# Transformer layer: two gated FFNs, MLA plus mLSTM mixer, gated embedding step

A Trainium2 kernel in raw Bass, and a series of changes to it. Each change is traced through the code, then its result is given.

The kernel carries a 512-token, 1024-feature state through a gated FFN, a mixer with an MLA and a two-directional mLSTM branch, a second gated FFN and a gated per-layer embedding. Weights stream as 195 numbered chunks through a ring of four `w_raw` slots: SP loads a chunk, ACT makes `w_hi`, DVE makes the remainder `w_lo`, and the PE forms three products from the pairs. The counts `w_loaded`, `w_hi_done`, `w_lo_done` and `w_used` order that ring, while `Boundary` signals order the norms between stages. Eight PSUM banks and an SBUF arena with fixed offsets are reused from stage to stage. Every dependency between engines, and several within one engine, rests on an explicit `then_inc` and `wait_ge`.

## The inputs

The reference program's inputs, by name, type and shape:

~~~text
x: float32 [1, 512, 1024]
p: float32 [1, 1, 512, 256]
positions: int32 [1, 512]
ffn1_pre_norm: float32 [1, 1024]
ffn1_post_norm: float32 [1, 1024]
ffn1_w_gate: float32 [1, 1024, 2816]
ffn1_w_up: float32 [1, 1024, 2816]
ffn1_w_down: float32 [1, 2816, 1024]
mix_pre_norm: float32 [1, 1024]
mix_post_norm: float32 [1, 1024]
w_in: float32 [1, 1024, 4144]
mla_q_norm: float32 [1, 256]
mla_kv_norm: float32 [1, 256]
mla_w_uq: float32 [1, 256, 768]
mla_w_uk: float32 [1, 256, 512]
mla_w_uv: float32 [1, 256, 512]
ml_conv_w: float32 [1, 5, 512]
ml_conv_b: float32 [1, 512]
ml_i_bias: float32 [1, 2, 4]
ml_f_bias: float32 [1, 2, 4]
ml_head_norm: float32 [1, 512]
w_branch_mla: float32 [1, 512, 1024]
w_branch_ml: float32 [1, 512, 1024]
w_out: float32 [1, 1024, 1024]
ffn2_pre_norm: float32 [1, 1024]
ffn2_post_norm: float32 [1, 1024]
ffn2_w_gate: float32 [1, 1024, 2816]
ffn2_w_up: float32 [1, 1024, 2816]
ffn2_w_down: float32 [1, 2816, 1024]
ple_pre_norm: float32 [1, 1024]
ple_post_norm: float32 [1, 1024]
ple_w_proj: float32 [1, 256, 1024]
ple_w_gate: float32 [1, 1024, 1024]
~~~

## The kernel

This version passes the check below. Parts that the changes do not touch are left out, as marked.

~~~python
from contextlib import ExitStack
import numpy as np
import concourse.bass as bass
from concourse import mybir
ALU = mybir.AluOpType
ACT = mybir.ActivationFunctionType
AX = mybir.AxisListType
F32 = mybir.dt.float32
F32R = mybir.dt.float32r
I32 = mybir.dt.int32
P = 128
S = 512
D = 1024
KD = D // P
TB = S // P
F = 2816
KF = F // P
PLE = 256
EPS = 1e-6
RANK = 256
HEADS, NOPE, ROPE, VDIM = 8, 64, 32, 64
MLH, MLQK, MLV = 4, 64, 128
CONV = 5
BIG = 1e30
SCALE = float((NOPE + ROPE) ** -0.5)
RING = 4
CH = 1024
C_KV, C_KR = RANK, 2 * RANK
C_MQ = C_KR + ROPE
C_MK = C_MQ + MLH * MLQK
C_MV = C_MK + MLH * MLQK
C_I = C_MV + MLH * MLV
C_F = C_I + 2 * MLH
C_MO = C_F + 2 * MLH
C_G = C_MO + MLH * MLV
UP1 = 0
UPN = 4 * (F // 256)
DN1 = UP1 + UPN
CQ = DN1 + KF
SPC = CQ + 4
MQK = SPC + 1
UQ = MQK + 4
UK = UQ + 2
UV = UK + 1
GAC = UV + 1
BA = GAC + 8
MV = BA + 4
MO = MV + 4
GBC = MO + 4
BB = GBC + 8
WO = BB + 4
UP2 = WO + 8
DN2 = UP2 + UPN
EP = DN2 + KF
PG = EP + 2
CHUNKS = PG + 8
VEC_ROWS = [("ffn1_pre_norm", 8), ("ffn1_post_norm", 8), ("mix_pre_norm", 8), ("mix_post_norm", 8),
            ("ffn2_pre_norm", 8), ("ffn2_post_norm", 8), ("ple_pre_norm", 8), ("ple_post_norm", 8),
            ("mla_q_norm", 2), ("mla_kv_norm", 2), ("ml_conv_b", 4), ("ml_conv_w", 4 * CONV)]
VEC = {}
NVEC = 0
for _name, _rows in VEC_ROWS:
    VEC[_name] = NVEC
    NVEC += _rows
YBANK = [4, 5, 6, 7, 0, 1, 2, 3]
R1_BANK, HSTAT_BANK, R2_BANK = 0, 2, 3
def loaded_totals():
    dmas = {SPC: 5, UQ: 6, UQ + 1: 6}
    slot, out = [0] * RING, []
    for n in range(CHUNKS):
        slot[n % RING] += 16 * dmas.get(n, 1)
        out.append(slot[n % RING])
    return out
LOADED = loaded_totals()
def program(nc, w, const, out):
    ctx = ExitStack()
    with ctx:
        block_build(nc, w, const, out, ctx)
def block_build(nc, w, const, out, ctx):
    cursor = [(nc.sbuf_base + 63) // 64 * 64]
    def at(name, shape, dt, offset):
        return nc.alloc_sbuf_tensor_at(name, shape, dt, offset=offset)
    def sb(name, shape, dt=F32):
        n = int(np.prod(shape[1:])) * 4
        t = at(name, shape, dt, cursor[0])
        cursor[0] += (n + 31) // 32 * 32
        return t
# ... lines 88 to 101 left out
    KB = 1024
    assert A0 + 97 * KB <= nc.sbuf_usable_end, (A0, nc.sbuf_usable_end)
    def ar(name, shape, kb, dt=F32):
        return at(name, shape, dt, A0 + int(kb * KB))
# ... lines 106 to 115 left out
    CS = ar("CS", [P, S], 88)
# ... lines 117 to 119 left out
    Q = ar("Q", [P, HEADS, S], 16.5)
    K = ar("K", [P, HEADS, S], 32.5)
# ... lines 122 to 125 left out
    O = ar("O", [P, TB, S], 64.5)
    PT = ar("PT", [P, 2, S], 72.5)
# ... lines 128 to 131 left out
    oT_lo = ar("oT_lo", [P, 4, S], 24.5, F32R)
    gates_b = ar("gates_b", [P, 8, S], 32.5)
    V = ar("V", [P, TB, S], 48.5)
    og = ar("og", [P, TB, S], 56.5)
    HS = ar("HS", [P, TB, S], 64.5)
    K_tm = ar("K_tm", [P, TB, 256], 72.5)
    C = ar("C", [P, 2, 2, P], 84.5)
    maskbig = ar("maskbig", [P, 2, P], 86.5)
    Mrows = ar("Mrows", [P, S], 88)
    headnorm = ar("headnorm", [P, S], 94)
    cx = ar("cx", [P, 2, TB, 4, 8], 96)
    e_sb = ar("e_sb", [P, KD, S], 20)
    p_tm = [ar("p_tm0", [P, 2, PLE], 88), ar("p_tm1", [P, 2, PLE], 94)]
    pT_hi = ar("pT_hi", [P, 2, S], 40, F32R)
    pT_lo = ar("pT_lo", [P, 2, S], 44, F32R)
    o_sb = ar("o_sb", [P, TB, D], 50)
    B = [ctx.enter_context(nc.psum_tensor(f"bank{i}", [P, S], F32)) for i in range(8)]
    used = [0]
    def scol(n):
        a = used[0]
        used[0] += n
        assert used[0] <= 320
        return small[:, a:a + n]
    nw = [scol(16) for _ in range(4)]
    r1c = scol(4)
# ... lines 157 to 173 left out
    def sem(name):
        return ctx.enter_context(nc.semaphore(name))
# ... lines 176 to 184 left out
        def __init__(self, prefix):
            super().__init__()
            self.prefix = prefix
        def __missing__(self, name):
            self[name] = sem(f"{self.prefix}_{name}")
            return self[name]
    class Boundary:
        signals = Signals("boundary")
        PER = {"y_ready": (8, 7, 0, 7, 0), "ysq_dve": (0, 4, 4, 4, 0), "ysq_act": (0, 4, 4, 4, 8),
# ... lines 194 to 197 left out
        def __init__(self, n):
            self.n = n
        def __getitem__(self, name):
            return self.signals[name]
        def wait(self, eng, name, value):
            eng.wait_ge(self.signals[name], sum(self.PER[name][:self.n]) + value)
    bs = [Boundary(n) for n in range(5)]
    def three(o, ws, a_hi, a_lo, start, stop):
        whi, wlo = ws
        nc.tensor.matmul(o, whi, a_hi, start=start, stop=False)
        nc.tensor.matmul(o, whi, a_lo, start=False, stop=False)
        return nc.tensor.matmul(o, wlo, a_hi, start=False, stop=stop)
    def three_tm(o, ws, a_hi, a_lo, start, stop):
        whi, wlo = ws
        nc.tensor.matmul(o, a_hi, whi, start=start, stop=False)
        nc.tensor.matmul(o, a_hi, wlo, start=False, stop=False)
        return nc.tensor.matmul(o, a_lo, whi, start=False, stop=stop)
    def wv(n, a, b):
        s = n % RING
        return w_hi[:, s, a:b], w_lo[:, s, a:b]
# ... lines 218 to 225 left out
    def split_lo(dve, n, it=0):
        if n >= CHUNKS:
            return
        s = n % RING
        dve.wait_ge(w_hi_done, n + 1 + 4 * it)
        nc.vector.tensor_tensor(w_lo[:, s, :], w_raw[:, s, :], w_hi[:, s, :].bitcast(F32),
                                ALU.subtract).then_inc(w_lo_done, 1)
    hi_next, lo_next = [0], [0]
    def hi_upto(act, n):
        while hi_next[0] <= min(n, CHUNKS - 1):
            split_hi(act, hi_next[0])
            hi_next[0] += 1
    def lo_upto(dve, n):
        while lo_next[0] <= min(n, CHUNKS - 1):
            split_lo(dve, lo_next[0])
            lo_next[0] += 1
    def act_after(act, n):
        hi_upto(act, n + 3)
        act.wait_ge(w_used, n + 1)
    def dve_after(dve, n):
        lo_upto(dve, n + 3)
        dve.wait_ge(w_used, n + 1)
    dn, an, pn = [0], [0], [0]
    def dlink(dve, ins):
        dn[0] += 1
        ins.then_inc(dve_step, 1)
        dve.wait_ge(dve_step, dn[0])
    def alink(act, ins):
        an[0] += 1
        ins.then_inc(act_step, 1)
        act.wait_ge(act_step, an[0])
    def plink(pool, ins):
        pn[0] += 1
        ins.then_inc(pool_step, 1)
        pool.wait_ge(pool_step, pn[0])
    def rsqrt(dve, dst, src, n, inv):
        x, y, t, u = (a[:, 0:n] for a in nw)
        dlink(dve, nc.vector.tensor_scalar(x, src, inv, EPS, ALU.mult, ALU.add))
# ... lines 264 to 273 left out
    def col(name, m):
        c = VEC[name] + m
        return cols[:, c:c + 1]
    def bcast_rows(o, c, last_only=True):
        for tb in range(TB):
            last = nc.tensor.matmul(o[:, tb * P:(tb + 1) * P], c[:, tb:tb + 1].broadcast_to([P, P]), ident[:],
                                    start=True, stop=True)
        return last
    def token_sums(o, src):
        for tb in range(TB):
            last = nc.tensor.matmul(o[:, tb:tb + 1], src[:, tb * P:(tb + 1) * P], ones[:, 0:1], start=True, stop=True)
        return last
    def boundary_pe(pe, n, filler=None):
        b = bs[n]
        for p in range(KD):
            b.wait(pe, "ysq_act" if p % 2 == 0 else "ysq_dve", p // 2 + 1)
            for tb in range(TB):
                last = nc.tensor.matmul(B[YBANK[0]][:, tb:tb + 1], scratch[:, p % 4, tb * P:(tb + 1) * P],
                                        ones[:, 0:1], start=(p == 0 and tb == 0), stop=(p == KD - 1),
                                        skip_group_check=True)
            last.then_inc(b["y_sum"], 1)
        if filler:
            filler(0)
        b.wait(pe, "r1_ready", 1)
        bcast_rows(B[R1_BANK], r1c).then_inc(b["r1b_ready"], 1)
        if filler:
            filler(1)
    def y_tile(n, dve_side, eng, p, ready, src):
        b = bs[n]
        ready(eng, p)
        if p >= 4:
            b.wait(eng, "y_sum", p - 3)
        if dve_side:
            dlink(eng, nc.vector.tensor_copy(ys[:, p, :], src(p)))
# ... lines 308 to 311 left out
    def post_norm_dve(dve, n, post):
        b = bs[n]
        b.wait(dve, "y_sum", KD)
        rsqrt(dve, r1c, B[YBANK[0]][:, 0:TB], TB, 1.0 / D).then_inc(b["r1_ready"], 1)
        b.wait(dve, "r1b_ready", 1)
    def h_tile_dve(dve, n, m, post):
        b = bs[n]
        t = tbuf[:, m % 2, :]
        dlink(dve, nc.vector.scalar_tensor_tensor(t, ys[:, m, :], post(m), B[R1_BANK][:], ALU.mult, ALU.mult))
        nc.vector.tensor_tensor(h[:, m, :], h[:, m, :], t, ALU.add).then_inc(b["h_ready"], 1)
    def v_lo_dve(dve, n, m, pre):
        b = bs[n]
        b.wait(dve, "vhi_ready", m + 1)
        b.wait(dve, "h_ready", m + 1)
        nc.vector.scalar_tensor_tensor(v_lo[:, m, :], h[:, m, :], pre(m), v_hi[:, m, :].bitcast(F32),
                                       ALU.mult, ALU.subtract).then_inc(b["v_ready"], 1)
    def boundary_dve(dve, n, post, pre):
        post_norm_dve(dve, n, post)
        for m in range(KD):
            h_tile_dve(dve, n, m, post)
            if m >= 1:
                v_lo_dve(dve, n, m - 1, pre)
        v_lo_dve(dve, n, KD - 1, pre)
    def v_tiles_act(act, n, pre):
        b = bs[n]
        for m in range(KD):
            b.wait(act, "h_ready", m + 1)
            nc.scalar.activation(v_hi[:, m, :], h[:, m, :], ACT.Copy, scale=pre(m)).then_inc(b["vhi_ready"], 1)
            if m >= 4:
                b.wait(act, "h_acc", m - 3)
            nc.scalar.activation(scratch[:, m % 4, :], h[:, m, :], ACT.Square).then_inc(b["hsq_ready"], 1)
    def h_squares_pool(pool, n):
        b = bs[n]
        for m in range(KD):
            b.wait(pool, "hsq_ready", m + 1)
            if m == 0:
                nc.gpsimd.tensor_copy(sqacc[:], scratch[:, 0, :]).then_inc(b["h_acc"], 1)
            else:
                b.wait(pool, "h_acc", m)
                nc.gpsimd.tensor_tensor(sqacc[:], sqacc[:], scratch[:, m % 4, :], ALU.add).then_inc(b["h_acc"], 1)
    def lead_pe(pe, n, N):
        b = bs[n]
        for j in range(4):
            pe.wait_ge(w_lo_done, N + j + 1)
            for kk in range(4):
                k = 4 * (j % 2) + kk
                if j < 2:
                    b.wait(pe, "v_ready", max(k + 1, 2))
                for f in range(2):
                    c = kk * 256 + f * P
                    last = three(B[4 + 2 * (j // 2) + f][:], wv(N + j, c, c + P), v_hi[:, k, :], v_lo[:, k, :],
                                 k == 0, k == KD - 1)
            last.then_inc(w_used, 1)
            if j == 2:
                b.wait(pe, "h_acc", KD)
                token_sums(B[HSTAT_BANK], sqacc).then_inc(b["h2_ready"], 1)
        b.wait(pe, "r2_ready", 1)
        bcast_rows(B[R2_BANK], rc).then_inc(b["r2b_ready"], 1)
    def lead_dve(dve, n, N):
        b = bs[n]
        lo_upto(dve, N + 4)
        b.wait(dve, "h2_ready", 1)
        rsqrt(dve, rc, B[HSTAT_BANK][:, 0:TB], TB, 1.0 / D).then_inc(b["r2_ready"], 1)
        lo_upto(dve, N + 5)
        b.wait(dve, "r2b_ready", 1)
        nc.vector.tensor_copy(r_b[:], B[R2_BANK][:]).then_inc(b["rb_ready"], 1)
        b.wait(dve, "rb_ready", 1)
    def lead_act(act, n, N):
        hi_upto(act, N + 5)
    def ffn(n, N, DN, wg, wu, wd):
        gate0, silu0 = sem(f"f{n}_gate0"), sem(f"f{n}_silu0")
        gate_scaled, silu_done = sem(f"f{n}_gate_scaled"), sem(f"f{n}_silu_done")
        silu_r, prod_done = sem(f"f{n}_silu_r"), sem(f"f{n}_prod_done")
        phi, prod_ready = sem(f"f{n}_phi"), sem(f"f{n}_prod_ready")
        NI = F // 256
        yb = bs[n + 1]
        def sp_load(sp, i, j):
            m = N + j
            src = (wg if j < 2 else wu)[0, (j % 2) * 512:(j % 2) * 512 + 512, bass.ds(i * 256, 256)]
            sp.dma_start(w_raw[:, m % RING, :].rearrange("p (k c) -> p k c", k=4),
                         src.rearrange("(k p) c -> p k c", p=P)).then_inc(w_loaded[m % RING], 16)
        def sp_prog(sp):
            for j in range(4):
                if N + j >= RING:
                    sp.wait_ge(w_lo_done, N + j - RING + 1)
                sp_load(sp, 0, j)
            with sp.Fori(1, NI) as i:
                for j in range(4):
                    sp.wait_ge(w_lo_done, 4 * i + (N + j - RING + 1))
                    sp_load(sp, i, j)
            def down(k, j):
                m = DN + j
                sp.wait_ge(w_lo_done, k + (DN - RING + 1))
                sp.dma_start(w_raw[:, m % RING, :], wd[0, bass.ds(k * P, P), :]).then_inc(w_loaded[m % RING], 16)
            with sp.Fori(0, KF // 4) as i:
                for j in range(4):
                    down(4 * i + j, j)
            for j in range(KF // 4 * 4, KF):
                down(j, j)
        def pe_prog(pe):
            lead_pe(pe, n, N)
            bs[n].wait(pe, "rb_ready", 1)
            with pe.Fori(1, NI) as i:
                for j in range(4):
                    pe.wait_ge(w_lo_done, 4 * i + (N + j + 1))
                    if j == 0:
                        pe.wait_ge(gate_scaled, 2 * i)
                    if j == 2:
                        pe.wait_ge(prod_done, 2 * i)
                    for kk in range(4):
                        k = 4 * (j % 2) + kk
                        for f in range(2):
                            c = kk * 256 + f * P
                            last = three(B[2 * (j // 2) + f][:], wv(N + j, c, c + P), v_hi[:, k, :], v_lo[:, k, :],
                                         k == 0, k == KD - 1)
                    last.then_inc(w_used, 1)
            def down(k, j, first=False, final=False):
                pe.wait_ge(w_lo_done, k + (DN + 1))
                ph = prod_hi[:, k, :] if isinstance(k, int) else prod_hi[:, bass.ds(k, 1), :].rearrange("p a s -> p (a s)")
                pl = prod_lo[:, k, :] if isinstance(k, int) else prod_lo[:, bass.ds(k, 1), :].rearrange("p a s -> p (a s)")
                for m in range(KD):
                    if first and m == 4:
                        pe.wait_ge(gate_scaled, 2 * NI)
                    if first and m == 6:
                        pe.wait_ge(prod_done, 2 * NI)
                    last = three(B[YBANK[m]][:], wv(DN + j, m * P, (m + 1) * P), ph, pl, first, final)
                    if final and m < KD - 1:
                        last.then_inc(yb["y_ready"], 1)
                last.then_inc(w_used, 1)
            pe.wait_ge(prod_ready, 2 * (NI - 1))
            for k in range(4):
                down(k, k, first=(k == 0))
            with pe.Fori(1, KF // 4) as i:
                for j in range(4):
                    down(4 * i + j, j)
            pe.wait_ge(prod_ready, 2 * NI)
            for k in range(KF // 4 * 4, KF):
                down(k, k, final=(k == KF - 1))
# ... lines 450 to 490 left out
        def silu_act(act, i, first):
            for f in range(2):
                act.wait_ge(gate0 if first else gate_scaled, (f + 1) if first else 2 * i + (f + 1))
                nc.scalar.activation(scratch[:, f, :], scratch[:, f, :], ACT.Silu).then_inc(silu0 if first else silu_done, 1)
        def phi_act(act, i, first):
            for f in range(2):
                act.wait_ge(prod_done, 2 * i + (f + 1))
                o = prod_hi[:, 2 * i + f, :] if first else prod_hi[:, bass.ds(2 * i + f, 1), :].rearrange("p a s -> p (a s)")
                nc.scalar.activation(o, scratch[:, 2 + f, :], ACT.Copy).then_inc(phi, 1)
# ... lines 500 to 515 left out
        def y_wait(eng, p):
            if p < KD - 1:
                yb.wait(eng, "y_ready", p + 1)
            else:
                eng.wait_ge(w_used, DN + KF)
        return sp_prog, pe_prog, dve_prog, act_prog, y_wait
    f1 = ffn(0, UP1, DN1, w["ffn1_w_gate"], w["ffn1_w_up"], w["ffn1_w_down"])
    f2 = ffn(2, UP2, DN2, w["ffn2_w_gate"], w["ffn2_w_up"], w["ffn2_w_down"])
    def half_post(a):
        return lambda m: halfpost[:, 8 * a + m:8 * a + m + 1]
    def gain(name):
        return lambda m: col(name, m)
    def ybank(p):
        return B[YBANK[p]][:]
    ms = Signals("mix")
    w_in = w["w_in"]
    def sp_chunk(sp, n, pieces):
        if n >= RING:
            sp.wait_ge(w_lo_done, n - RING + 1)
        for dst, src in pieces:
            sp.dma_start(dst, src).then_inc(w_loaded[n % RING], 16)
    def raw(n):
        return w_raw[:, n % RING, :]
    def cols4(sp, n, wt, half, c0):
        sp_chunk(sp, n, [(raw(n).rearrange("p (k c) -> p k c", k=4),
                          wt[0, half * 512:half * 512 + 512, c0:c0 + 256].rearrange("(k p) c -> p k c", p=P))])
    def cols2(sp, n, wt, r0, c0):
        sp_chunk(sp, n, [(raw(n).rearrange("p (k c) -> p k c", k=2),
                          wt[0, r0:r0 + 256, c0:c0 + 512].rearrange("(k p) c -> p k c", p=P))])
    def mixer_sp(sp):
        for j in range(4):
            cols4(sp, CQ + j, w_in, j % 2, 256 * (j // 2))
        r = raw(SPC).rearrange("p (k c) -> p k c", k=KD)
        wk = w_in[0].rearrange("(k p) c -> p k c", p=P)
        sp_chunk(sp, SPC, [(r[:, :, 64:96], wk[:, :, C_KR:C_KR + 32]),
                           (r[:, :, 96:112], wk[:, :, C_KR + 16:C_KR + 32]),
                           (r[:, :, 112:128], wk[:, :, C_KR:C_KR + 16]),
                           (r[:, :, 0:8], wk[:, :, C_I:C_I + 8]),
                           (r[:, :, 32:40], wk[:, :, C_F:C_F + 8])])
        for j in range(4):
            cols4(sp, MQK + j, w_in, j % 2, C_MQ + 256 * (j // 2))
        for j in range(2):
            r = raw(UQ + j).rearrange("p (k h c) -> p k h c", k=2, h=4)
            q4 = w["mla_w_uq"][0].rearrange("(k p) (h c) -> p k h c", p=P, c=NOPE + ROPE)
            pcs = []
            s = (UQ + j) % RING
            sp.wait_ge(w_lo_done, UQ + j - RING + 1)
            for dst0, c0, c1 in ((0, 0, 96), (96, 80, 96), (112, 64, 80)):
                for k in range(2):
                    pcs.append((r[:, k, :, dst0:dst0 + c1 - c0], q4[:, k, 4 * j:4 * j + 4, c0:c1]))
            for dst, src in pcs:
                sp.dma_start(dst, src).then_inc(w_loaded[s], 16)
        cols2(sp, UK, w["mla_w_uk"], 0, 0)
        cols2(sp, UV, w["mla_w_uv"], 0, 0)
        for j in range(8):
            cols4(sp, GAC + j, w_in, j % 2, C_G + 256 * (j // 2))
        for j in range(4):
            cols4(sp, BA + j, w["w_branch_mla"], 0, 256 * j)
        for j in range(4):
            cols2(sp, MV + j, w_in, 256 * j, C_MV)
        for j in range(4):
            cols2(sp, MO + j, w_in, 256 * j, C_MO)
        for j in range(8):
            cols4(sp, GBC + j, w_in, j % 2, C_G + D + 256 * (j // 2))
        for j in range(4):
            cols4(sp, BB + j, w["w_branch_ml"], 0, 256 * j)
        for j in range(8):
            cols4(sp, WO + j, w["w_out"], j % 2, 256 * (j // 2))
    MQB = [1, 2, 3, 4]
    QB = [7, 0, 1, 2]
    KVB = [3, 4, 7, 0]
    VB = [1, 2, 3, 4]
    def fm_pair(pe, n, half, banks, a_hi, a_lo, ktiles):
        pe.wait_ge(w_lo_done, n + 1)
        for kk in range(4):
            k = 4 * half + kk
            for f in range(2):
                c = kk * 256 + f * P
                last = three(B[banks[f]][:], wv(n, c, c + P), a_hi[:, k, :], a_lo[:, k, :], k == 0, k == ktiles - 1)
        last.then_inc(w_used, 1)
    def q_padded(hh, c):
        return (mqk if hh % 2 == 0 else tbuf)[:, hh // 2, c * P:(c + 1) * P]
    def mixer_pe(pe):
        lead_pe(pe, 1, CQ)
        pe.wait_ge(w_lo_done, SPC + 1)
        for k in range(KD):
            last = three(B[0][:], wv(SPC, k * P, (k + 1) * P), v_hi[:, k, :], v_lo[:, k, :], k == 0, k == KD - 1)
        last.then_inc(w_used, 1)
        bs[1].wait(pe, "rb_ready", 1)
        fm_pair(pe, MQK, 0, MQB[0:2], v_hi, v_lo, KD)
        pe.wait_ge(ms["cq_sq"], 4)
        for g in range(2):
            for tb in range(TB):
                for f in range(2):
# ... lines 610 to 664 left out
        for hd in range(HEADS + 1):
            for b in range(TB):
                if hd < HEADS:
# ... lines 668 to 670 left out
                    nc.tensor.matmul(B[2 + s % 3][:], Q[:, hd, b * P:(b + 1) * P], K[:, hd, :], start=True,
                                     stop=True).then_inc(ms["scores"], 1)
                if hd >= 1:
                    t = 4 * (hd - 1) + b
# ... lines 675 to 696 left out
        MVB = [2, 3, 4, 7]
# ... lines 698 to 717 left out
        for d in range(2):
            pe.wait_ge(ms["rows"], d + 1)
            for c in range(TB):
                last = nc.tensor.transpose(B[2 + d][:, c * P:(c + 1) * P], scratch[:, d, c * P:(c + 1) * P], ident[:])
# ... lines 722 to 736 left out
        def mb(u):
            d, c = units[u]
            if u >= 1:
                pe.wait_ge(ms["Ebig"], 4 * u)
                pe.wait_ge(ms["Sm"], u)
            for hh in range(MLH):
                r = 32 * d + 4 * d + hh
                last = nc.tensor.matmul(B[2][:, hh * P:(hh + 1) * P],
                                        ident[32 * d:32 * d + 8, r:r + 1].broadcast_to([8, P]),
                                        Mrows[32 * d:32 * d + 8, c * P:(c + 1) * P], start=True, stop=True)
            last.then_inc(ms["Mb"], 1)
            for hh in range(MLH):
                last = nc.tensor.matmul(B[7][:, hh * P:(hh + 1) * P], mqk[:, 2 + hh // 2, c * P:(c + 1) * P],
                                        q_padded(hh, c), start=True, stop=True)
            last.then_inc(ms["QK"], 1)
        pe.wait_ge(ms["q_split"], 6)
        mb(0)
        for u in range(8):
            d, c = units[u]
            if u % 2 == 0:
                if u >= 2:
                    pe.wait_ge(ms["gb"], u)
            fm_pair(pe, GBC + u, u % 2, [0, 1], v_hi, v_lo, KD)
            if u < 7:
                mb(u + 1)
            first, final = u < 2, u >= 6
            pe.wait_ge(ms["Sm"], u + 1)
            if not final:
                pe.wait_ge(ms["Kp"], u + 1)
            if u >= 1:
                pe.wait_ge(ms["den"], u)
                pe.wait_ge(ms["Cnew"], 6 * min(u, 6))
            for hh in range(MLH):
                nc.tensor.matmul(B[3][:, hh * P:(hh + 1) * P], scratch[:, u % 2, hh * P:(hh + 1) * P],
                                 V[:, c, hh * P:(hh + 1) * P], start=True, stop=True)
                last = nc.tensor.matmul(B[6][:, 64 + hh:65 + hh], scratch[:, u % 2, hh * P:(hh + 1) * P], ones[:, 0:1],
                                        start=True, stop=True)
            if not first:
                for hh in range(MLH):
                    pr, q = hh // 2, q_padded(hh, c)
                    nc.tensor.matmul(B[4][:, hh * P:(hh + 1) * P], q, C[:, d, pr, :], start=True, stop=True)
                    last = nc.tensor.matmul(B[6][:, 68 + hh:69 + hh], q, nstate[:, 2 * d + pr:2 * d + pr + 1],
                                            start=True, stop=True)
            kp = [sqacc[:, 256 * (u % 2) + P * pr:256 * (u % 2) + P * (pr + 1)] for pr in range(2)]
            if not final:
                for pr in range(2):
                    last = nc.tensor.matmul(B[6][:, 72 + pr:73 + pr], kp[pr], ones[:, 0:1], start=True, stop=True)
            last.then_inc(ms["num"], 1)
            if not final:
                for pr in range(2):
                    last = nc.tensor.matmul(B[5][:, 256 * pr:256 * pr + 256], kp[pr], V[:, c, 256 * pr:256 * pr + 256],
                                            start=True, stop=True)
                last.then_inc(ms["Cps"], 1)
        pe.wait_ge(ms["hn"], 16)
# ... lines 791 to 804 left out
        for g in range(4):
            for half in range(2):
                if g == 0:
                    pe.wait_ge(ms["mixed"], 4 * (half + 1))
                fm_pair(pe, WO + 2 * g + half, half, [YBANK[2 * g], YBANK[2 * g + 1]], v_hi, v_lo, KD)
    UNITS = [(0, 0), (1, 3), (0, 1), (1, 2), (0, 2), (1, 1), (0, 3), (1, 0)]
    def conv_tile(dve, ct):
        o = mqk[:, ct, :]
        wc = VEC["ml_conv_w"]
# ... lines 814 to 824 left out
    def v4(ap):
        return ap.rearrange("p (a b) -> p a b", a=4)
    def mixer_dve(dve):
# ... lines 828 to 859 left out
        for ct in range(4):
            dve_after(dve, MQK + 1 + 2 * (ct // 2))
            nc.vector.tensor_tensor(conv_in[:, ct, 2:S + 2], B[MQB[ct]][:], r_b[:], ALU.mult).then_inc(ms["conv_in"], 1)
        dve.wait_ge(ms["rkb_ready"], 1)
        rkb = scratch[:, 3, :]
# ... lines 865 to 882 left out
        def ga_out(g):
            dve_after(dve, GAC + 2 * g + 1)
            for f in range(2):
                nc.vector.tensor_tensor(gates_a[:, 2 * g + f, :], B[f][:], r_b[:], ALU.mult).then_inc(ms["ga"], 1)
# ... lines 887 to 920 left out
        for d in range(2):
            def rv(ap):
                return ap if d == 0 else ap[:, ::-1]
            RQ = scratch[:, d, :]
# ... lines 925 to 967 left out
        def gb_out(g):
            dve_after(dve, GBC + 2 * g + 1)
            for f in range(2):
                nc.vector.tensor_tensor(gates_b[:, 2 * g + f, :], B[f][:], r_b[:], ALU.mult).then_inc(ms["gb"], 1)
        ebig(0)
        for u in range(8):
# ... lines 974 to 1000 left out
            if u < 6:
                dve.wait_ge(ms["Cps"], u + 1)
                for hh in range(MLH):
# ... lines 1004 to 1008 left out
                    else:
                        dc = decb[b0:b0 + 64, 8 * d + 2 * c + pr:8 * d + 2 * c + pr + 1]
                        nc.vector.scalar_tensor_tensor(st, st, dc, src, ALU.mult, ALU.add).then_inc(ms["Cnew"], 1)
                for pr in range(2):
                    st = nstate[:, 2 * d + pr:2 * d + pr + 1]
                    if u < 2:
                        nc.vector.tensor_copy(st, B[6][:, 72 + pr:73 + pr]).then_inc(ms["Cnew"], 1)
                    else:
                        dc = decb[:, 8 * d + 2 * c + pr:8 * d + 2 * c + pr + 1]
# ... lines 1018 to 1021 left out
        dve.wait_ge(ms["hn_sq"], 16)
        dve.wait_ge(ms["og"], TB)
        dlink(dve, rsqrt(dve, hrs, hsq, 16, 1.0 / MLV))
        for tb in range(TB):
# ... lines 1026 to 1035 left out
        def mix_lo(m):
            dve.wait_ge(ms["mixhi"], m + 1)
            nc.vector.tensor_tensor(v_lo[:, m, :], gates_b[:, m, :], v_hi[:, m, :].bitcast(F32),
                                    ALU.subtract).then_inc(ms["mixed"], 1)
# ... lines 1040 to 1052 left out
    def mixer_act(act):
        lead_act(act, 1, CQ)
        bs[1].wait(act, "h_acc", KD)
        for t in range(4):
            hi_upto(act, CQ + 4 + 2 * (t // 2))
# ... lines 1058 to 1090 left out
        for ct in range(4):
            act.wait_ge(ms["conv_done"], ct + 1)
            nc.scalar.activation(mqk[:, ct, :], mqk[:, ct, :], ACT.Silu,
                                 bias=col("ml_conv_b", ct)).then_inc(ms["mqk_done"], 1)
        act_after(act, MV + 3)
        for tb in range(TB):
# ... lines 1097 to 1104 left out
        for d in range(2):
            act.wait_ge(ms["RQ_T"], d + 1)
            src = B[2 + d][:].rearrange("p (c q r) -> p c q r", c=4, q=4)
            nc.scalar.activation(cx[:, d, :, 0, :], src[:, :, 0, 0:8], ACT.Copy).then_inc(ms["cx"], 1)
            nc.scalar.activation(cx[:, d, :, 1:4, :], src[:, :, 1:4, 0:8], ACT.Exp).then_inc(ms["cx"], 1)
        for pr in range(2):
            act.wait_ge(ms["kT_T"], pr + 1)
            nc.scalar.activation(K_tm[:, :, pr * P:(pr + 1) * P], v4(B[4 + 3 * pr][:]), ACT.Copy).then_inc(ms["K_tm"], 1)
        act.wait_ge(ms["decb_ps"], 1)
        for d in range(2):
            for par in range(2):
                r = slice(64 * par, 64 * par + 64)
                src = B[6][r, 32 * d:32 * d + 32].rearrange("p (c r) -> p c r", c=4)[:, :, 4 * d + par:4 * d + par + 3:2]
                nc.scalar.activation(decb[r, 8 * d:8 * d + 8].rearrange("p (c r) -> p c r", c=4), src,
                                     ACT.Copy).then_inc(ms["decb"], 1)
        for u in range(8):
            act.wait_ge(ms["Ebig"], 4 * u + 4)
            nc.scalar.activation(scratch[:, u % 2, :], scratch[:, u % 2, :], ACT.Exp, scale=-1.0).then_inc(ms["Eexp"], 1)
            hi_upto(act, GBC + u + 3)
        hi_upto(act, GBC + 10)
        for m in range(8):
            act.wait_ge(ms["gb"], m + 1)
            nc.scalar.activation(gates_b[:, m, :], gates_b[:, m, :], ACT.Sigmoid).then_inc(ms["gb_sig"], 1)
        for i in range(16):
            tb, hh = HN_ORDER[i // 4], i % 4
            act.wait_ge(ms["hs"], 5 + i // 4)
            nc.scalar.activation(scratch[:, i // 4, hh * P:(hh + 1) * P],
                                 HS[:, tb, hh * P:(hh + 1) * P], ACT.Square,
                                 accum_out=hsq[:, 4 * tb + hh:4 * tb + hh + 1]).then_inc(ms["hn_sq"], 1)
        for j in range(4):
            act.wait_ge(ms["bTT"], j + 1)
            nc.scalar.activation(oT_hi[:, j, :], B[3 + j % 2][:], ACT.Copy).then_inc(ms["bT_hi"], 1)
        for m in range(8):
            hi_upto(act, BB + 3 + m // 2)
            act.wait_ge(ms["mx_t"], m + 1)
            nc.scalar.activation(v_hi[:, m, :], gates_b[:, m, :], ACT.Copy).then_inc(ms["mixhi"], 1)
    HN_ORDER = [c for _, c in UNITS[4:]]
    def mixer_pool(pool):
        for ct in (2, 3):
            pool.wait_ge(ms["mqk_done"], 4)
            nc.gpsimd.tensor_scalar(mqk[:, ct, :], mqk[:, ct, :], float(MLQK ** -0.5), None, ALU.mult).then_inc(ms["mqk_done"], 1)
        pool.wait_ge(late_in, 16)
        for tb in range(TB):
            pool.wait_ge(ms["mo"], tb + 1)
            nc.gpsimd.tensor_tensor(og[:, tb, :], og[:, tb, :], headnorm[:], ALU.mult).then_inc(ms["og"], 1)
        pool.wait_ge(ms["rows"], 2)
        pool.wait_ge(ms["og"], TB)
        for ct in range(2):
            nc.gpsimd.tensor_copy(tbuf[64:128, ct, :], mqk[64:128, ct, :]).then_inc(ms["q_split"], 1)
            pool.wait_ge(ms["q_split"], 3 * ct + 1)
            nc.gpsimd.memset(tbuf[0:64, ct, :], 0.0).then_inc(ms["q_split"], 1)
            pool.wait_ge(ms["q_split"], 3 * ct + 2)
            nc.gpsimd.memset(mqk[64:128, ct, :], 0.0).then_inc(ms["q_split"], 1)
            pool.wait_ge(ms["q_split"], 3 * ct + 3)
        pool.wait_ge(ms["cx"], 4)
        pool.wait_ge(ms["K_tm"], 2)
        for u in range(9):
            if u < 6:
                d, c = UNITS[u]
                if u >= 2:
                    pool.wait_ge(ms["Cps"], u - 1)
                nc.gpsimd.tensor_tensor(v4(sqacc[:, 256 * (u % 2):256 * (u % 2) + 256]), v4(K_tm[:, c, :]),
                                        cx[:, d, c, 3, 4 * d:4 * d + 4][:, :, None].broadcast_to([P, MLH, MLQK]),
                                        ALU.mult).then_inc(ms["Kp"], 1)
            if u >= 1:
                x = u - 1
                d, c = UNITS[x]
                pool.wait_ge(ms["den"], x + 1)
                tmp = v4(scratch[:, 2 + x % 2, :])
                rd = den[:, 4 * (x % 2):4 * (x % 2) + 4][:, :, None].broadcast_to([P, MLH, P])
                if x < 4:
                    nc.gpsimd.tensor_tensor(v4(HS[:, c, :]), tmp, rd, ALU.mult).then_inc(ms["hs"], 1)
                else:
                    plink(pool, nc.gpsimd.tensor_tensor(tmp, tmp, rd, ALU.mult))
                    pool.wait_ge(ms["hs"], 4)
                    nc.gpsimd.tensor_tensor(HS[:, c, :], HS[:, c, :], scratch[:, 2 + x % 2, :], ALU.add).then_inc(ms["hs"], 1)
    def y_wo(after):
        return lambda eng, p: after(eng, WO + 2 * (p // 2) + 1)
    def y_dn(f):
        return f[4]
    ps = Signals("ple")
    EB = [5, 6, 7, 1]
    def p_embed_pe(pe):
        for k in range(2):
            for tb in range(TB):
                last = nc.tensor.transpose(B[EB[k]][:, tb * P:(tb + 1) * P], p_tm[tb // 2][:, tb % 2, k * P:(k + 1) * P], ident[:])
            last.then_inc(ps["pT"], 1)
    def e_filler(pe):
        def run(i):
            if i == 0:
                pe.wait_ge(p_in, 32)
                p_embed_pe(pe)
                pe.wait_ge(ps["pT_split"], 2)
            if i == 1:
                pe.wait_ge(ps["e_out"], 4)
            pe.wait_ge(w_lo_done, EP + i + 1)
            for q in range(4):
                for k in range(2):
                    c = k * 512 + q * P
                    last = three(B[EB[q]][:], wv(EP + i, c, c + P), pT_hi[:, k, :], pT_lo[:, k, :], k == 0, k == 1)
            last.then_inc(w_used, 1)
        return run
    def pT_act(act):
        for k in range(2):
            act.wait_ge(ps["pT"], k + 1)
            nc.scalar.activation(pT_hi[:, k, :], B[EB[k]][:], ACT.Copy).then_inc(ps["pT_hi"], 1)
    def pT_dve(dve):
        for k in range(2):
            dve.wait_ge(ps["pT_hi"], k + 1)
            nc.vector.tensor_tensor(pT_lo[:, k, :], B[EB[k]][:], pT_hi[:, k, :].bitcast(F32),
                                    ALU.subtract).then_inc(ps["pT_split"], 1)
    def e_act(act, i):
        hi_upto(act, EP + i + 3)
        act.wait_ge(w_used, EP + i + 1)
        for q in range(4):
            nc.scalar.activation(e_sb[:, 4 * i + q, :], B[EB[q]][:], ACT.Copy).then_inc(ps["e_out"], 1)
    def gate_pe(pe):
        pe.wait_ge(ps["e_out"], 8)
        lead_pe(pe, 3, PG)
        bs[3].wait(pe, "rb_ready", 1)
        for g in (2, 3):
            for half in range(2):
                fm_pair(pe, PG + 2 * g + half, half, [2 * (g - 2), 2 * (g - 2) + 1], v_hi, v_lo, KD)
    GB_ = YBANK
    def gate_dve(dve):
        lead_dve(dve, 3, PG)
        def scale(m):
            dve_after(dve, PG + 2 * (m // 2) + 1)
            nc.vector.tensor_tensor(ys[:, m, :], B[YBANK[m]][:], r_b[:], ALU.mult).then_inc(ps["g_scaled"], 1)
        def times_e(m):
            dve.wait_ge(ps["g_sig"], m + 1)
            nc.vector.tensor_tensor(ys[:, m, :], ys[:, m, :], e_sb[:, m, :], ALU.mult).then_inc(ps["gy"], 1)
# ... lines 1237 to 1248 left out
    OB = [1, 2, 3, 5]
    def o_copy_dve(dve, m):
        dve.wait_ge(ps["o_T"], m + 1)
        nc.vector.tensor_copy(o_sb[:, :, m * P:(m + 1) * P], v4(B[OB[m % 4]][:])).then_inc(ps["o_out"], 1)
# ... lines 1253 to 1266 left out
    def gsq(act, p):
        b = bs[4]
        act.wait_ge(ps["gy"], p + 1)
        if p >= 4:
            b.wait(act, "y_sum", p - 3)
        else:
            bs[3].wait(act, "h_acc", KD)
        nc.scalar.activation(scratch[:, p % 4, :], ys[:, p, :], ACT.Square).then_inc(b["ysq_act"], 1)
    def final_pe(pe):
        b = bs[4]
        for p in range(KD):
            b.wait(pe, "ysq_act", p + 1)
            for tb in range(TB):
                last = nc.tensor.matmul(B[YBANK[0]][:, tb:tb + 1], scratch[:, p % 4, tb * P:(tb + 1) * P],
                                        ones[:, 0:1], start=(p == 0 and tb == 0), stop=(p == KD - 1),
                                        skip_group_check=True)
            last.then_inc(b["y_sum"], 1)
        b.wait(pe, "r1_ready", 1)
        bcast_rows(B[R1_BANK], r1c).then_inc(b["r1b_ready"], 1)
# ... lines 1286 to 1294 left out
    def _(sp):
        sp.dma_start(ident[:], const["ident"]).then_inc(consts_in, 16)
        sp.dma_start(x_tm[:], w["x"][0].rearrange("(b p) d -> p b d", p=P)).then_inc(x_in, 16)
        r = 0
        for name, rows in VEC_ROWS:
            src = w[name][0]
            src = src.rearrange("j (m p) -> (j m) p", p=P) if name == "ml_conv_w" else src.rearrange("(m p) -> m p", p=P)
            sp.dma_start(vec_rows[r:r + rows, :], src).then_inc(consts_in, 16)
            r += rows
        sp.dma_start(ifb[0:8, 0:1], w["ml_i_bias"].rearrange("a d h -> (d h) a")).then_inc(consts_in, 16)
        sp.dma_start(ifb[0:8, 1:2], w["ml_f_bias"].rearrange("a d h -> (d h) a")).then_inc(consts_in, 16)
        sp.dma_start(trig[:], const["trig"]).then_inc(pos_in, 16)
        sp.dma_start(pos_i[:], w["positions"].broadcast_to([P, S])).then_inc(pos_in, 16)
        sp.dma_start(headnorm[:], w["ml_head_norm"].broadcast_to([P, S])).then_inc(late_in, 16)
        f1[0](sp)
        mixer_sp(sp)
        f2[0](sp)
        for i in range(2):
            sp.dma_start(p_tm[i][:], w["p"][0, 0, 256 * i:256 * i + 256].rearrange("(b p) d -> p b d", p=P)).then_inc(p_in, 16)
        for j in range(2):
            cols2(sp, EP + j, w["ple_w_proj"], 0, 512 * j)
        for j in range(8):
            cols4(sp, PG + j, w["ple_w_gate"], j % 2, 256 * (j // 2))
        for q in range(4):
            sp.wait_ge(ps["o_out"], q + 1)
            sp.wait_ge(o_act, q + 1)
            sp.dma_start(out[0, :, q * 256:(q + 1) * 256].rearrange("(b p) d -> p b d", p=P),
                         o_sb[:, :, q * 256:(q + 1) * 256]).then_inc(out_stored, 16)
        sp.wait_ge(out_stored, 64)
    @block.gpsimd
    def _(pool):
        nc.gpsimd.memset(ones[:], 1.0).then_inc(ones_made, 1)
        h_squares_pool(pool, 0)
        h_squares_pool(pool, 1)
        bs[1].wait(pool, "y_sum", KD)
        plink(pool, nc.gpsimd.memset(maskbig[:], 0.0))
        for d in range(2):
# ... lines 1332 to 1338 left out
    def _(dve):
# ... lines 1340 to 1375 left out
        for p in range(1, KD, 2):
            y_tile(3, True, dve, p, f2[4], ybank)
        bs[3].wait(dve, "y_sum", KD)
        rsqrt(dve, r1c, B[YBANK[0]][:, 0:TB], TB, 1.0 / D).then_inc(bs[3]["r1_ready"], 1)
        pT_dve(dve)
        lo_upto(dve, EP + 2)
        bs[3].wait(dve, "r1b_ready", 1)
        lo_upto(dve, EP + 4)
        for m in range(KD):
# ... lines 1385 to 1415 left out
    def _(pe):
        pe.wait_ge(consts_in, 16 * (3 + len(VEC_ROWS)))
        pe.wait_ge(ones_made, 1)
        nc.tensor.transpose(B[3][:, 0:NVEC], vec_rows[0:NVEC, :], ident[0:NVEC, 0:NVEC]).then_inc(vecs_T, 1)
        pe.wait_ge(x_in, 16)
        for m in range(KD):
# ... lines 1422 to 1435 left out
TWO_PI = [6.28125, 0.0019350051879882812, 3.019813448190689e-07, 1.0253131677018246e-11]
_OUTS = (1, S, D)
def kernel(**inputs):
# ... lines 1439 to 1444 left out
    for name, a in inputs.items():
        a = _np.ascontiguousarray(a)
        arrays[f"in_{name}"] = a
        w[name] = nc.dram_tensor(f"in_{name}", a.shape, _mybir.dt.from_np(a.dtype), kind="ExternalInput").ap()
# ... lines 1449 to 1451 left out
    trig[64:128, 0] = _np.tile(freq, 4)
# ... lines 1453 to 1457 left out
    const = {k: nc.dram_tensor(k, arrays[k].shape, F32, kind="ExternalInput").ap() for k in ("ident", "trig")}
    out = nc.dram_tensor("out", _OUTS, F32, kind="ExternalOutput").ap()
# ... lines 1460 to 1462 left out
~~~

## The check

Each version is built for the chip and then run in the instruction-level simulator with its race detector on. The run must end, and the outputs must be finite and agree with the reference within bounds. A version can fail by a data race (a PSUM bank conflict among them), a semaphore race, a deadlock, NaN or inf, wrong values, a read of memory that it has not written, or a refusal by the build. The simulator fills memory that was never written with NaN and refuses most reads of bytes that still belong to an earlier tile.

## Change 1, to the kernel above

~~~diff
--- before.py
+++ after.py
@@ -141,7 +141,7 @@
     headnorm = ar("headnorm", [P, S], 94)
     cx = ar("cx", [P, 2, TB, 4, 8], 96)
     e_sb = ar("e_sb", [P, KD, S], 20)
-    p_tm = [ar("p_tm0", [P, 2, PLE], 88), ar("p_tm1", [P, 2, PLE], 94)]
+    p_tm = ar("p_tm", [P, TB, PLE], 36)
     pT_hi = ar("pT_hi", [P, 2, S], 40, F32R)
     pT_lo = ar("pT_lo", [P, 2, S], 44, F32R)
     o_sb = ar("o_sb", [P, TB, D], 50)
@@ -593,8 +593,6 @@
                 c = kk * 256 + f * P
                 last = three(B[banks[f]][:], wv(n, c, c + P), a_hi[:, k, :], a_lo[:, k, :], k == 0, k == ktiles - 1)
         last.then_inc(w_used, 1)
-    def q_padded(hh, c):
-        return (mqk if hh % 2 == 0 else tbuf)[:, hh // 2, c * P:(c + 1) * P]
     def mixer_pe(pe):
         lead_pe(pe, 1, CQ)
         pe.wait_ge(w_lo_done, SPC + 1)
@@ -746,10 +744,10 @@
                                         Mrows[32 * d:32 * d + 8, c * P:(c + 1) * P], start=True, stop=True)
             last.then_inc(ms["Mb"], 1)
             for hh in range(MLH):
-                last = nc.tensor.matmul(B[7][:, hh * P:(hh + 1) * P], mqk[:, 2 + hh // 2, c * P:(c + 1) * P],
-                                        q_padded(hh, c), start=True, stop=True)
+                b0 = 64 * (hh % 2)
+                last = nc.tensor.matmul(B[7][:, hh * P:(hh + 1) * P], mqk[b0:b0 + 64, 2 + hh // 2, c * P:(c + 1) * P],
+                                        mqk[b0:b0 + 64, hh // 2, c * P:(c + 1) * P], start=True, stop=True)
             last.then_inc(ms["QK"], 1)
-        pe.wait_ge(ms["q_split"], 6)
         mb(0)
         for u in range(8):
             d, c = units[u]
@@ -773,9 +771,10 @@
                                         start=True, stop=True)
             if not first:
                 for hh in range(MLH):
-                    pr, q = hh // 2, q_padded(hh, c)
-                    nc.tensor.matmul(B[4][:, hh * P:(hh + 1) * P], q, C[:, d, pr, :], start=True, stop=True)
-                    last = nc.tensor.matmul(B[6][:, 68 + hh:69 + hh], q, nstate[:, 2 * d + pr:2 * d + pr + 1],
+                    b0, pr = 64 * (hh % 2), hh // 2
+                    q = mqk[b0:b0 + 64, pr, c * P:(c + 1) * P]
+                    nc.tensor.matmul(B[4][:, hh * P:(hh + 1) * P], q, C[b0:b0 + 64, d, pr, :], start=True, stop=True)
+                    last = nc.tensor.matmul(B[6][:, 68 + hh:69 + hh], q, nstate[b0:b0 + 64, 2 * d + pr:2 * d + pr + 1],
                                             start=True, stop=True)
             kp = [sqacc[:, 256 * (u % 2) + P * pr:256 * (u % 2) + P * (pr + 1)] for pr in range(2)]
             if not final:
@@ -1120,7 +1119,7 @@
         for u in range(8):
             act.wait_ge(ms["Ebig"], 4 * u + 4)
             nc.scalar.activation(scratch[:, u % 2, :], scratch[:, u % 2, :], ACT.Exp, scale=-1.0).then_inc(ms["Eexp"], 1)
-            hi_upto(act, GBC + u + 3)
+            hi_upto(act, GBC + u + 2)
         hi_upto(act, GBC + 10)
         for m in range(8):
             act.wait_ge(ms["gb"], m + 1)
@@ -1147,15 +1146,6 @@
         for tb in range(TB):
             pool.wait_ge(ms["mo"], tb + 1)
             nc.gpsimd.tensor_tensor(og[:, tb, :], og[:, tb, :], headnorm[:], ALU.mult).then_inc(ms["og"], 1)
-        pool.wait_ge(ms["rows"], 2)
-        pool.wait_ge(ms["og"], TB)
-        for ct in range(2):
-            nc.gpsimd.tensor_copy(tbuf[64:128, ct, :], mqk[64:128, ct, :]).then_inc(ms["q_split"], 1)
-            pool.wait_ge(ms["q_split"], 3 * ct + 1)
-            nc.gpsimd.memset(tbuf[0:64, ct, :], 0.0).then_inc(ms["q_split"], 1)
-            pool.wait_ge(ms["q_split"], 3 * ct + 2)
-            nc.gpsimd.memset(mqk[64:128, ct, :], 0.0).then_inc(ms["q_split"], 1)
-            pool.wait_ge(ms["q_split"], 3 * ct + 3)
         pool.wait_ge(ms["cx"], 4)
         pool.wait_ge(ms["K_tm"], 2)
         for u in range(9):
@@ -1187,12 +1177,12 @@
     def p_embed_pe(pe):
         for k in range(2):
             for tb in range(TB):
-                last = nc.tensor.transpose(B[EB[k]][:, tb * P:(tb + 1) * P], p_tm[tb // 2][:, tb % 2, k * P:(k + 1) * P], ident[:])
+                last = nc.tensor.transpose(B[EB[k]][:, tb * P:(tb + 1) * P], p_tm[:, tb, k * P:(k + 1) * P], ident[:])
             last.then_inc(ps["pT"], 1)
     def e_filler(pe):
         def run(i):
             if i == 0:
-                pe.wait_ge(p_in, 32)
+                pe.wait_ge(p_in, 16)
                 p_embed_pe(pe)
                 pe.wait_ge(ps["pT_split"], 2)
             if i == 1:
@@ -1309,8 +1299,8 @@
         f1[0](sp)
         mixer_sp(sp)
         f2[0](sp)
-        for i in range(2):
-            sp.dma_start(p_tm[i][:], w["p"][0, 0, 256 * i:256 * i + 256].rearrange("(b p) d -> p b d", p=P)).then_inc(p_in, 16)
+        bs[3].wait(sp, "y_sum", KD)
+        sp.dma_start(p_tm[:], w["p"][0, 0].rearrange("(b p) d -> p b d", p=P)).then_inc(p_in, 16)
         for j in range(2):
             cols2(sp, EP + j, w["ple_w_proj"], 0, 512 * j)
         for j in range(8):
~~~

The change replaces `q_padded` and its `q_split` preparation with 64-row slices of `mqk`, `C` and `nstate`, shortens one `hi_upto` lookahead, and loads one `p_tm` after `y_sum`. Two things are to be checked: whether `mqk` is final before `mb` reads it without the `q_split` wait, and whether the delayed `p_tm` load overwrites no live bytes and closes no cycle of waits.

ACT writes the four `mqk` tiles under `ACT.Silu`, and the pool scales tiles 2 and 3 once more, six `mqk_done` increments in all. The only printed writes after those were the `q_split` memsets, which go together with the wait on them. The new `p_tm` takes 4 KB, from 36 to 40; `e_sb` ends at 36 and `pT_hi` starts at 40. `boundary_pe` raises `y_sum` to 8 ahead of `filler(0)`, so SP's new wait does not depend on `p_in`, which alone does not show that it closes no cycle of waits. The first place does not decide.

In `mb(0)`, head 0 has its stationary operand at partitions 0 to 63 and writes `B[7][:, 0:128]`. Head 1 has its own at 64 to 127 and writes `B[7][:, 128:256]`. Both outputs cover all 128 partitions, and no wait stands between them.

The Trainium skill's page "PSUM — Partial Sum Buffer" says that different row tiles cannot access one bank at the same time and that software must order them. These two writes are unordered and collide. `B[4]` and `B[6]` have the same fault, but only from `u = 2`, behind `mb(0)`.

Verdict: it fails with a data race.

Result: the version failed with a data race.

~~~text
PsumBankConflict: PSUM bank conflict (core 0): PE WRITE(bank7) and the earlier PE WRITE(bank7) both use PSUM bank 7, partitions 0-31, and nothing orders them: the earlier instruction is PE instruction #2808 and engine PE is only synchronized with PE instructions through #2803. PSUM collision: two Tensor Engine matmuls from different row tiles (stationary operands at SBUF partitions 0 and 64, tiling mode 64x128) write the same PSUM bank quadrant (partitions 0-127 and 0-127) without ordering. The PE array runs different row tiles of one tiling mode concurrently; on trn2 this is NRT error 1004 (PSUM_COLLISION) at 4 or more fp32 columns per matmul and silently wrong sums at 1-2 columns. Order the two with a semaphore wait, or put them on different banks. (neuron-cc's scheduler fences such pairs, in a pass concourse does not run; Tile serializes the accesses to each PSUM bank.)
[cut]
~~~

## Change 2, to the kernel above

~~~diff
--- before.py
+++ after.py
@@ -354,12 +354,12 @@
         for j in range(4):
             pe.wait_ge(w_lo_done, N + j + 1)
             for kk in range(4):
-                k = 4 * (j % 2) + kk
-                if j < 2:
+                k = 4 * (j // 2) + kk
+                if j % 2 == 0:
                     b.wait(pe, "v_ready", max(k + 1, 2))
                 for f in range(2):
                     c = kk * 256 + f * P
-                    last = three(B[4 + 2 * (j // 2) + f][:], wv(N + j, c, c + P), v_hi[:, k, :], v_lo[:, k, :],
+                    last = three(B[4 + 2 * (j % 2) + f][:], wv(N + j, c, c + P), v_hi[:, k, :], v_lo[:, k, :],
                                  k == 0, k == KD - 1)
             last.then_inc(w_used, 1)
             if j == 2:
@@ -387,7 +387,8 @@
         yb = bs[n + 1]
         def sp_load(sp, i, j):
             m = N + j
-            src = (wg if j < 2 else wu)[0, (j % 2) * 512:(j % 2) * 512 + 512, bass.ds(i * 256, 256)]
+            up, half = (j // 2, j % 2) if not isinstance(i, int) else (j % 2, j // 2)
+            src = (wu if up else wg)[0, half * 512:half * 512 + 512, bass.ds(i * 256, 256)]
             sp.dma_start(w_raw[:, m % RING, :].rearrange("p (k c) -> p k c", k=4),
                          src.rearrange("(k p) c -> p k c", p=P)).then_inc(w_loaded[m % RING], 16)
         def sp_prog(sp):
@@ -410,7 +411,6 @@
                 down(j, j)
         def pe_prog(pe):
             lead_pe(pe, n, N)
-            bs[n].wait(pe, "rb_ready", 1)
             with pe.Fori(1, NI) as i:
                 for j in range(4):
                     pe.wait_ge(w_lo_done, 4 * i + (N + j + 1))
~~~

The change makes `lead_pe` alternate output pairs within each half of `k`, reorders the first loads in `sp_load` to match, and drops the `rb_ready` wait in `pe_prog`. Two things are to be checked: whether `B[R2_BANK]` is read into `r_b` before `pe_prog` rewrites that bank, and whether the chunk order `lead_pe` assumes is the order loaded for every caller, at `CQ` and `PG` too.

`lead_pe` ends with `bcast_rows(B[R2_BANK], rc)` into bank 3, and `lead_dve` copies that bank into `r_b` before it raises `rb_ready`. The loop in `pe_prog` writes `B[2 * (j // 2) + f]`, so it rewrites bank 3 first at `j == 2` of `i = 1`, behind `pe.wait_ge(prod_done, 2 * i)` at 2. The dropped wait was not the only one before that write, and this place does not decide.

For the FFNs, `sp_load` with the integer `i = 0` gives gate half 0, up half 0, gate half 1, up half 1, which is the order `lead_pe` now takes. `mixer_sp` still calls `cols4(sp, CQ + j, w_in, j % 2, 256 * (j // 2))`. Chunk `CQ + 1` thus holds rows 512 to 1023 of columns 0 to 255, and `CQ + 2` holds rows 0 to 511 of columns 256 to 511.

`lead_pe` multiplies `CQ + 1` by `k` 0 to 3 into banks 6 and 7, and `CQ + 2` by `k` 4 to 7 into banks 4 and 5. Rows and columns are both mismatched. The `PG` chunks keep the old order too. `w_used` still rises once per chunk, and `lead_dve` still waits for `r2b_ready`, which the PE raises behind all four chunks, so the sums are simply wrong values.

Verdict: it gives wrong values.

Result: the version gave wrong values.

~~~text
output 0 (1, 512, 1024): relative error 8.833e-01 (under 2e-2 is asked for); farthest at (0, 4, 33): -0.02408844232559204 for 22.808135986328125
~~~

## Change 3, to the kernel above

~~~diff
--- before.py
+++ after.py
@@ -65,7 +65,7 @@
 YBANK = [4, 5, 6, 7, 0, 1, 2, 3]
 R1_BANK, HSTAT_BANK, R2_BANK = 0, 2, 3
 def loaded_totals():
-    dmas = {SPC: 5, UQ: 6, UQ + 1: 6}
+    dmas = {SPC: 5, UQ: 3, UQ + 1: 3}
     slot, out = [0] * RING, []
     for n in range(CHUNKS):
         slot[n % RING] += 16 * dmas.get(n, 1)
@@ -141,7 +141,7 @@
     headnorm = ar("headnorm", [P, S], 94)
     cx = ar("cx", [P, 2, TB, 4, 8], 96)
     e_sb = ar("e_sb", [P, KD, S], 20)
-    p_tm = [ar("p_tm0", [P, 2, PLE], 88), ar("p_tm1", [P, 2, PLE], 94)]
+    p_tm = ar("p_tm", [P, TB, PLE], 36)
     pT_hi = ar("pT_hi", [P, 2, S], 40, F32R)
     pT_lo = ar("pT_lo", [P, 2, S], 44, F32R)
     o_sb = ar("o_sb", [P, TB, D], 50)
@@ -593,8 +593,6 @@
                 c = kk * 256 + f * P
                 last = three(B[banks[f]][:], wv(n, c, c + P), a_hi[:, k, :], a_lo[:, k, :], k == 0, k == ktiles - 1)
         last.then_inc(w_used, 1)
-    def q_padded(hh, c):
-        return (mqk if hh % 2 == 0 else tbuf)[:, hh // 2, c * P:(c + 1) * P]
     def mixer_pe(pe):
         lead_pe(pe, 1, CQ)
         pe.wait_ge(w_lo_done, SPC + 1)
@@ -746,10 +744,10 @@
                                         Mrows[32 * d:32 * d + 8, c * P:(c + 1) * P], start=True, stop=True)
             last.then_inc(ms["Mb"], 1)
             for hh in range(MLH):
-                last = nc.tensor.matmul(B[7][:, hh * P:(hh + 1) * P], mqk[:, 2 + hh // 2, c * P:(c + 1) * P],
-                                        q_padded(hh, c), start=True, stop=True)
+                b0 = 64 * (hh % 2)
+                last = nc.tensor.matmul(B[7][:, hh * P:(hh + 1) * P], mqk[b0:b0 + 64, 2 + hh // 2, c * P:(c + 1) * P],
+                                        mqk[b0:b0 + 64, hh // 2, c * P:(c + 1) * P], start=True, stop=True)
             last.then_inc(ms["QK"], 1)
-        pe.wait_ge(ms["q_split"], 6)
         mb(0)
         for u in range(8):
             d, c = units[u]
@@ -773,9 +771,10 @@
                                         start=True, stop=True)
             if not first:
                 for hh in range(MLH):
-                    pr, q = hh // 2, q_padded(hh, c)
-                    nc.tensor.matmul(B[4][:, hh * P:(hh + 1) * P], q, C[:, d, pr, :], start=True, stop=True)
-                    last = nc.tensor.matmul(B[6][:, 68 + hh:69 + hh], q, nstate[:, 2 * d + pr:2 * d + pr + 1],
+                    b0, pr = 64 * (hh % 2), hh // 2
+                    q = mqk[b0:b0 + 64, pr, c * P:(c + 1) * P]
+                    nc.tensor.matmul(B[4][:, hh * P:(hh + 1) * P], q, C[b0:b0 + 64, d, pr, :], start=True, stop=True)
+                    last = nc.tensor.matmul(B[6][:, 68 + hh:69 + hh], q, nstate[b0:b0 + 64, 2 * d + pr:2 * d + pr + 1],
                                             start=True, stop=True)
             kp = [sqacc[:, 256 * (u % 2) + P * pr:256 * (u % 2) + P * (pr + 1)] for pr in range(2)]
             if not final:
@@ -1120,7 +1119,7 @@
         for u in range(8):
             act.wait_ge(ms["Ebig"], 4 * u + 4)
             nc.scalar.activation(scratch[:, u % 2, :], scratch[:, u % 2, :], ACT.Exp, scale=-1.0).then_inc(ms["Eexp"], 1)
-            hi_upto(act, GBC + u + 3)
+            hi_upto(act, GBC + u + 2)
         hi_upto(act, GBC + 10)
         for m in range(8):
             act.wait_ge(ms["gb"], m + 1)
@@ -1147,15 +1146,6 @@
         for tb in range(TB):
             pool.wait_ge(ms["mo"], tb + 1)
             nc.gpsimd.tensor_tensor(og[:, tb, :], og[:, tb, :], headnorm[:], ALU.mult).then_inc(ms["og"], 1)
-        pool.wait_ge(ms["rows"], 2)
-        pool.wait_ge(ms["og"], TB)
-        for ct in range(2):
-            nc.gpsimd.tensor_copy(tbuf[64:128, ct, :], mqk[64:128, ct, :]).then_inc(ms["q_split"], 1)
-            pool.wait_ge(ms["q_split"], 3 * ct + 1)
-            nc.gpsimd.memset(tbuf[0:64, ct, :], 0.0).then_inc(ms["q_split"], 1)
-            pool.wait_ge(ms["q_split"], 3 * ct + 2)
-            nc.gpsimd.memset(mqk[64:128, ct, :], 0.0).then_inc(ms["q_split"], 1)
-            pool.wait_ge(ms["q_split"], 3 * ct + 3)
         pool.wait_ge(ms["cx"], 4)
         pool.wait_ge(ms["K_tm"], 2)
         for u in range(9):
@@ -1187,12 +1177,12 @@
     def p_embed_pe(pe):
         for k in range(2):
             for tb in range(TB):
-                last = nc.tensor.transpose(B[EB[k]][:, tb * P:(tb + 1) * P], p_tm[tb // 2][:, tb % 2, k * P:(k + 1) * P], ident[:])
+                last = nc.tensor.transpose(B[EB[k]][:, tb * P:(tb + 1) * P], p_tm[:, tb, k * P:(k + 1) * P], ident[:])
             last.then_inc(ps["pT"], 1)
     def e_filler(pe):
         def run(i):
             if i == 0:
-                pe.wait_ge(p_in, 32)
+                pe.wait_ge(p_in, 16)
                 p_embed_pe(pe)
                 pe.wait_ge(ps["pT_split"], 2)
             if i == 1:
@@ -1309,8 +1299,8 @@
         f1[0](sp)
         mixer_sp(sp)
         f2[0](sp)
-        for i in range(2):
-            sp.dma_start(p_tm[i][:], w["p"][0, 0, 256 * i:256 * i + 256].rearrange("(b p) d -> p b d", p=P)).then_inc(p_in, 16)
+        bs[3].wait(sp, "y_sum", KD)
+        sp.dma_start(p_tm[:], w["p"][0, 0].rearrange("(b p) d -> p b d", p=P)).then_inc(p_in, 16)
         for j in range(2):
             cols2(sp, EP + j, w["ple_w_proj"], 0, 512 * j)
         for j in range(8):
~~~

The change halves the `UQ` and `UQ + 1` counts in `loaded_totals`, replaces `q_padded` with 64-row slices, shortens one `hi_upto` lookahead, and loads a single `p_tm` after `y_sum`. Two things are to be checked: whether `mqk` is final before `mb` reads it without the `q_split` wait, and whether the `w_loaded` thresholds cover every DMA that `mixer_sp` issues into `w_raw`.

The last printed writes of `mqk` are ACT's four `ACT.Silu` tiles and the pool's scaling of tiles 2 and 3, six `mqk_done` increments. The memsets that used to rewrite rows 64 to 127 leave together with the `q_split` wait, so no later printed write stands against the reads in `mb`. This place does not decide.

For `UQ + j`, `pcs` gets one entry per column range and per `k`, six in all, and each becomes a `sp.dma_start` that adds 16 to `w_loaded[s]`. The table says three. Chunk 75 lies in slot 3 behind eighteen single-DMA chunks, so its semaphore starts at 288 and ends at 384, but `LOADED[75]` is 336. Half of the increments meet it, and nothing orders the completions of the six DMAs, so the wait of ACT's split does not name which of them have landed. That is a semaphore race.

The diff also sends row tiles at partitions 0 and 64 into bank 7 without a wait between them. That comes later: the score matmuls on `Q`, which these weights produce, precede `mb(0)` on the PE's queue.

Verdict: it fails with a semaphore race.

Result: the version failed with a semaphore race.

~~~text
SemaphoreRace: Activation (I-2634) waits for semaphore $103 w_loaded3 >= 336, which can be met by SP (I-241) (incremented it to 304), SP (I-242) (incremented it to 320), SP (I-243) (incremented it to 336) and also by SP (I-244) (incremented it to 352), SP (I-245) (incremented it to 368), SP (I-246) (incremented it to 384): on hardware the wait may pass after either.
~~~

## Change 4, to the kernel above

~~~diff
--- before.py
+++ after.py
@@ -773,9 +773,10 @@
                                         start=True, stop=True)
             if not first:
                 for hh in range(MLH):
-                    pr, q = hh // 2, q_padded(hh, c)
-                    nc.tensor.matmul(B[4][:, hh * P:(hh + 1) * P], q, C[:, d, pr, :], start=True, stop=True)
-                    last = nc.tensor.matmul(B[6][:, 68 + hh:69 + hh], q, nstate[:, 2 * d + pr:2 * d + pr + 1],
+                    b0, pr = 64 * (hh % 2), hh // 2
+                    q = mqk[b0:b0 + 64, pr, c * P:(c + 1) * P]
+                    nc.tensor.matmul(B[4][:, hh * P:(hh + 1) * P], q, C[b0:b0 + 64, d, pr, :], start=True, stop=True)
+                    last = nc.tensor.matmul(B[6][:, 68 + hh:69 + hh], q, nstate[b0:b0 + 64, 2 * d + pr:2 * d + pr + 1],
                                             start=True, stop=True)
             kp = [sqacc[:, 256 * (u % 2) + P * pr:256 * (u % 2) + P * (pr + 1)] for pr in range(2)]
             if not final:
~~~

The change makes the matmuls of queries with `C` and `nstate` take 64-row slices of `mqk` instead of `q_padded`, while `mb` and the `q_split` steps in `mixer_pool` stay. Two things are to be checked: whether rows `b0:b0 + 64` of `C` and `nstate` hold the state of head `hh`, and whether `mqk[b0:b0 + 64, pr, :]` holds that head's queries when these matmuls read it.

`K_tm` holds four heads of 64 keys per token, and the pool's `Kp` product keeps that order in `sqacc`. `kp[pr]` therefore has heads `2 * pr` and `2 * pr + 1` as 64 columns each, and its product with `ones` goes to `nstate` with rows `b0:b0 + 64` belonging to head `hh`. The decay is sliced alike, `decb[b0:b0 + 64, ...]`. The first place holds.

`mixer_pool` still runs `nc.gpsimd.memset(mqk[64:128, ct, :], 0.0)` for tiles 0 and 1, and the PE waits for `q_split` at 6 before `mb(0)`. For odd heads `mqk[64:128, pr, :]` is then zero, and their state terms vanish. That fault of values shows only when outputs are compared.

An earlier one stops the run. At `u = 2`, head 0 writes `B[4][:, 0:128]` from a stationary `q` at partition 0, and head 1 writes `B[4][:, 128:256]` from one at partition 64. Both cover bank 4 on all 128 partitions with no wait between them. The PE runs different row tiles of one tiling mode concurrently and PSUM does not arbitrate, so the two writes race.

Verdict: it fails with a data race.

Result: the version failed with a data race.

~~~text
PsumBankConflict: PSUM bank conflict (core 0): PE WRITE(bank4) and the earlier PE WRITE(bank4) both use PSUM bank 4, partitions 0-31, and nothing orders them: the earlier instruction is PE instruction #2940 and engine PE is only synchronized with PE instructions through #2899. PSUM collision: two Tensor Engine matmuls from different row tiles (stationary operands at SBUF partitions 0 and 64, tiling mode 64x128) write the same PSUM bank quadrant (partitions 0-127 and 0-127) without ordering. The PE array runs different row tiles of one tiling mode concurrently; on trn2 this is NRT error 1004 (PSUM_COLLISION) at 4 or more fp32 columns per matmul and silently wrong sums at 1-2 columns. Order the two with a semaphore wait, or put them on different banks. (neuron-cc's scheduler fences such pairs, in a pass concourse does not run; Tile serializes the accesses to each PSUM bank.)
[cut]
~~~
